# A change to a kernel

A Trainium2 kernel in raw Bass. Each change is traced through the code before it is run; then its result is given, and at the end why.

## The inputs

From the reference program:

~~~python
D_MODEL = 1024
BATCH = 1
SEQ = 2048
DEPTH = 1
CHUNK = 64
Q_BLOCK = 128
N_MIXERS = 3
D_FF = 4 * D_MODEL
EPS = 1e-6
A_HEADS = 8
A_HEAD_DIM = D_MODEL // (2 * A_HEADS)
A_V_DIM = 2 * A_HEAD_DIM
POOL_WINDOWS = (2, 4, 8, 16)
POOL_GROUP = D_MODEL // len(POOL_WINDOWS)
C_HEADS = 8
C_HEAD_DIM = D_MODEL // C_HEADS
C_KV_HEADS = 2
IDX_HEADS = 8
IDX_DIM = 64
TOPK_MAX = 256
C_SPLIT_SIZES = (C_HEADS * C_HEAD_DIM, C_KV_HEADS * C_HEAD_DIM, C_KV_HEADS * C_HEAD_DIM,
                 IDX_HEADS * IDX_DIM, IDX_DIM, IDX_HEADS)
C_IN = sum(C_SPLIT_SIZES)
kernel_name = "hybrid_diffattn_pool_dsa_trunk"
_drawn_inputs = setup_inputs
def setup_inputs(seed: int = 0) -> dict:
    key = jax.random.key(seed)
    ks = jax.random.split(key, 24)
    f32 = jnp.float32
    nA, nB, nC = _n_layers_of(0), _n_layers_of(1), _n_layers_of(2)
    def w(k, shape, fan_in, gain=1.0):
        return jax.random.normal(k, shape, f32) * (gain * fan_in ** -0.5)
    def g(k, shape):
        return 1.0 + 0.02 * jax.random.normal(k, shape, f32)
    def lam(k, shape):
        return 0.1 * jax.random.normal(k, shape, f32)
    return {
        "x": jax.random.normal(ks[0], (BATCH, SEQ, D_MODEL), f32),
        "norm1_g": g(ks[1], (DEPTH, D_MODEL)),
        "norm2_g": g(ks[2], (DEPTH, D_MODEL)),
        "a_w_in": w(ks[3], (nA, D_MODEL, 3 * D_MODEL), D_MODEL),
        "a_q_norm_g": g(ks[4], (nA, A_HEAD_DIM)),
        "a_k_norm_g": g(ks[5], (nA, A_HEAD_DIM)),
        "a_lambda_q1": lam(ks[6], (nA, A_HEAD_DIM)),
        "a_lambda_k1": lam(ks[7], (nA, A_HEAD_DIM)),
        "a_lambda_q2": lam(ks[8], (nA, A_HEAD_DIM)),
        "a_lambda_k2": lam(ks[9], (nA, A_HEAD_DIM)),
        "a_subln_g": g(ks[10], (nA, A_V_DIM)),
        "a_w_out": w(ks[11], (nA, A_HEADS * A_V_DIM, D_MODEL), A_HEADS * A_V_DIM, 0.5),
        "b_w_group": w(ks[12], (nB, len(POOL_WINDOWS), POOL_GROUP, POOL_GROUP), POOL_GROUP),
        "b_scale": g(ks[13], (nB, D_MODEL)),
        "c_w_in": w(ks[14], (nC, D_MODEL, C_IN), D_MODEL),
        "c_q_norm_g": g(ks[15], (nC, C_HEAD_DIM)),
        "c_k_norm_g": g(ks[16], (nC, C_HEAD_DIM)),
        "c_w_out": w(ks[17], (nC, C_HEADS * C_HEAD_DIM, D_MODEL), C_HEADS * C_HEAD_DIM, 0.5),
        "mlp_w1": w(ks[18], (DEPTH, D_MODEL, D_FF), D_MODEL),
        "mlp_w2": w(ks[19], (DEPTH, D_FF, D_MODEL), D_FF, 0.5),
    }
def setup_inputs(seed=0):
    import zlib
    import numpy as np
    out = dict(_drawn_inputs(seed))
    spreads = {}
    factors = {'norm1_g': 3.651,
     'norm2_g': 4.854,
     'a_q_norm_g': 7.743,
     'a_k_norm_g': 6.673,
     'a_lambda_q1': 5.427,
     'a_lambda_k2': 8.0,
     'a_subln_g': 6.43}
    for name, (base, spread) in spreads.items():
        noise = np.random.default_rng([zlib.crc32(name.encode()), seed]).standard_normal(out[name].shape)
        drawn = base * np.exp(spread * noise) if base else spread * noise
        out[name] = __import__('jax').numpy.asarray(drawn.astype(out[name].dtype))
    for name, factor in factors.items():
        out[name] = (out[name] * factor).astype(out[name].dtype)
    return out
~~~

## The kernel

This version passes the check below. Parts that the changes do not touch are left out, as marked.

~~~python
from contextlib import ExitStack
from dataclasses import dataclass
import concourse.bass as bass
from concourse import mybir
F32 = mybir.dt.float32
F32R = mybir.dt.float32r
BF16 = mybir.dt.bfloat16
ACT = mybir.ActivationFunctionType
ALU = mybir.AluOpType
AX = mybir.AxisListType
P = 128
S, D, DFF = 2048, 1024, 4096
H, DH = 8, 64
HD = 2 * DH
# ... lines 15 to 17 left out
BANK = 512
TPB = BANK // P
EPS = 1e-6
SCALE = DH ** -0.5
# ... lines 22 to 26 left out
def banks_of(t):
    return t // TPB + 1
def bank_width(t, bank):
    return min(BANK, (t + 1) * P - bank * BANK)
def pieces_of(t, m):
    nb = banks_of(t)
    if nb == 1:
        return [(0, 1, 2 * m + t % 2)]
    if nb == 2:
        return [(0, 2, 2 * m)]
    if nb == 3:
        wide, narrow = (2, 0) if t % 2 else (0, 2)
        return [(2, 1, narrow + 1), (0, 2, wide)] if m else [(0, 2, wide), (2, 1, narrow)]
    return [(0, 2, 0), (2, 2, 2)]
def piece_keys(t, first, banks):
    return slice(first * BANK, min((first + banks) * BANK, (t + 1) * P))
def count_of(t):
    return len(pieces_of(t, 0))
def own_mask(t):
    return banks_of(t) <= 2
def masks_through(a, m):
    h, t = a // NT, a % NT
    return 2 * (h * sum(own_mask(i) for i in range(NT)) + sum(own_mask(i) for i in range(t))) + m + 1
GROUPS = sum(banks_of(t) for t in range(NT))
PIECES = sum(count_of(t) for t in range(NT))
WIDE = sum(count_of(t) for t in range(NT) if count_of(t) > 1)
def split(a):
    return a // NT, a % NT
def group_count(a, n):
    h, t = split(a)
    return h * GROUPS + sum(banks_of(i) for i in range(t)) + n + 1
def groups_through(a):
    return group_count(a, banks_of(a % NT) - 1)
def piece_count(a, m, k):
    h, t = split(a)
    return 2 * (h * PIECES + sum(count_of(i) for i in range(t))) + m * count_of(t) + k + 1
def scores_through(a):
    return piece_count(a, 1, count_of(a % NT) - 1)
def wide_count(a, m, k):
    h, t = split(a)
    return 2 * (h * WIDE + sum(count_of(i) for i in range(t) if count_of(i) > 1)) + m * count_of(t) + k + 1
def sums_through(a):
    h, t = split(a)
    return h * sum(count_of(i) > 1 for i in range(NT)) + sum(count_of(i) > 1 for i in range(t + 1))
def last_users():
    users, held = {}, {}
    for a in range(H * NT):
        for m in range(2):
            for k, (first, banks, place) in enumerate(pieces_of(a % NT, m)):
                users[a, m, k] = [held[b] for b in range(place, place + banks) if b in held]
                for b in range(place, place + banks):
                    held[b] = (a, m, k)
    return users
LAST_USERS = last_users()
def output_tile(h, j):
    return j - OUT0 if h == H - 1 else -2
def turn_order():
    order = [("qk", n) for n in range(NT - 1)]
    for a in range(H * NT):
        h, j = split(a)
        qk = [("qk", a + NT - 1)] if a + NT - 1 < H * NT else []
        p = [("p", a - 1, n) for n in range(banks_of((a - 1) % NT))] if a else []
# ... lines 89 to 91 left out
        if j >= BIG:
            order += qk + u + p + o
        else:
            order += p[:1] + p[1:2] + u + p[2:] + qk + o
    order += [("u", NT - OUT0 - 1, n) for n in range(2)]
    order += [("p", H * NT - 1, n) for n in range(banks_of(NT - 1))]
# ... lines 98 to 102 left out
TURNS = {what: i for i, what in enumerate(turn_order())}
# ... lines 104 to 136 left out
def attention_engines(nc, ctx, x, norm1_g, w_in, q_g, k_g, lambdas, w_out, sub_g, norm2_g, o_dram, u_dram,
                      h_dram, u_ops, at, banks, mlp):
    def sb(name, shape, dt=F32):
        return ctx.enter_context(nc.sbuf_tensor(name, shape, dt))
    def sem(name):
        return ctx.enter_context(nc.semaphore(name))
    u_ring = at("u_ring", [P, US, 2, KT, P], F32R, 0)
    q_hi = at("q_hi", [P, 2, S], F32R, 64)
    q_lo = at("q_lo", [P, 2, S], F32R, 80)
    k_s = [at("k_s0", [P, 2, S], F32R, 32), at("k_s1", [P, 2, S], F32R, 96)]
# ... lines 147 to 149 left out
    pt_hi = at("pt_hi", [P, 2, BANK], F32R, 152)
    pt_lo = at("pt_lo", [P, 2, BANK], F32R, 156)
# ... lines 152 to 163 left out
    rows = mlp.rows
    qkv = rows[:, 0:6 * HD].rearrange("p (a c) -> p a c", a=2)
    qk_sq = rows[:, 6 * HD:6 * HD + 4 * (DH + 1)].rearrange("p (g d) -> p g d", g=4)
    qk_var = sb("qk_var", [P, 4])
    qk_rs = sb("qk_rs", [P, 4])
    qk_nat = sb("qk_nat", [P, 4, 2, DH])
    ident = sb("ident", [P, P])
    mask_l = sb("mask_l", [P, P], BF16)
    mask_r = sb("mask_r", [P, DH], BF16)
# ... lines 173 to 175 left out
    lam_v = sb("lam_v", [P, 4, DH])
    lam_w = qkv[:, 0, 0:2 * DH].rearrange("p (a d) -> p a d", a=2)
# ... lines 178 to 202 left out
    full = rows[:, 0:D].rearrange("p (n c) -> p n c", n=2)
# ... lines 204 to 206 left out
    def stage(pair, o):
        place = STAGE[pair, o][0]
        if place < 8:
            cols = slice(place // 2 * BANK, (place // 2 + 1) * BANK)
            return (q_hi, q_lo)[place % 2][:, :, cols]
        if place < 11:
            return p_stage[:, place - 8, 2 * BANK:4 * BANK].rearrange("p (k c) -> p k c", k=2)
        return y_stage[:, place - 11, :].rearrange("p (k c) -> p k c", k=2)
    def staged(pair, o, part):
        return stage(pair, o)[:, :, part * 2 * P:(part + 1) * 2 * P]
# ... lines 217 to 220 left out
    scores = banks[:, 0:4, :]
    flat = scores.rearrange("p b c -> p (b c)")
    turn = banks[:, 4:6, :]
    o_acc = banks[:, 6, :]
    proj = banks[:, 7, :]
    g1_loaded = sem("g1_loaded")
    consts_loaded, ident_set, consts_set = sem("consts_loaded"), sem("ident_set"), sem("consts_set")
# ... lines 228 to 241 left out
    q_hi_set, k_hi_set, q_lo_set, k_lo_set = (
        sem("q_hi_set"), sem("k_hi_set"), sem("q_lo_set"), sem("k_lo_set"))
    scored, piece_max, bias_set, exp_done = (
        sem("scored"), sem("piece_max"), sem("bias_set"), sem("exp_done"))
# ... lines 246 to 287 left out
    def low_weights(engine, hp, n):
        engine.wait_ge(w_hi_set, hp * 4 + n + 1)
        engine.tensor_tensor(w_piece(w_lo, n), raw_piece(n), w_piece(w_hi, n).bitcast(F32), ALU.subtract)\
            .then_inc(w_lo_set[n], 1)
    def pe_project(pe, n, half, quarters=(0, 1)):
        hp, j = split(n)
        if quarters[0] == 0:
            if half == 0 and n:
                pe.wait_ge(qkv_kept, n)
            if j == 0:
                for piece in (2 * half, 2 * half + 1):
                    pe.wait_ge(w_lo_set[piece], hp + 1)
            if hp == 0:
                pe.wait_ge(u_lo_set, n + 1)
            else:
                pe.wait_ge(u_loaded[n % US], 16 * ((n - NT) // US + 1))
        u = u_ring[:, n % US]
        for q in quarters:
            for kt in range(half * HALF + q * 2, half * HALF + q * 2 + 2):
                for part, w in ((0, w_hi), (0, w_lo), (1, w_hi)):
                    last = pe.matmul(proj[:, 0:3 * HD], u[:, part, kt, :], w[:, kt, :],
                                     start=(kt == 0 and part == 0 and w is w_hi),
                                     stop=(kt == KT - 1 and part == 1))
        if quarters[-1] == 1:
            last.then_inc(proj_half, 1)
    def act_keep_qkv(act, n):
        act.wait_ge(proj_half, 2 * n + 2)
        if n >= 2:
            act.wait_ge(qk_normed, n - 1)
            act.wait_ge(v_lo_set, n - 1)
        act.activation(qkv[:, n % 2, :], proj[:, 0:3 * HD], ACT.Copy).then_inc(qkv_kept, 1)
    def act_square_qk(act, n):
        act.wait_ge(qkv_kept, n + 1)
        if n:
            act.wait_ge(qk_var_set, n)
        act.activation(qk_sq[:, :, 0:DH], qkv[:, n % 2, 0:2 * HD].rearrange("p (g d) -> p g d", g=4),
                       ACT.Square, scale=DH ** -0.5).then_inc(qk_squared, 1)
    def dve_sum_qk(dve, n):
        dve.wait_ge(qk_squared, n + 1)
        if n:
            dve.wait_ge(qk_rs_set, n)
        dve.tensor_reduce(qk_var[:, :], qk_sq[:, :, :], AX.X, ALU.add).then_inc(qk_var_set, 1)
    def pool_factor_qk(pool, n):
        pool.wait_ge(qk_var_set, n + 1)
        if n:
            pool.wait_ge(qk_normed, n)
        pool.tensor_tensor(qk_rs[:, :], qk_var[:, :], minus_half[:, :], ALU.pow).then_inc(qk_rs_set, 1)
    def pool_norm_qk(pool, n):
        pool.wait_ge(qk_rs_set, n + 1)
        if n:
            pool.wait_ge(qk_turned, n)
        pool.tensor_tensor(
            qk_nat[:, :, :, :],
            qkv[:, n % 2, 0:2 * HD].rearrange("p (g d) -> p g d", g=4).unsqueeze(2)
            .to_broadcast([P, 4, 2, DH]),
            qk_rs[:, :].unsqueeze(2).unsqueeze(3).to_broadcast([P, 4, 2, DH]),
            ALU.mult).then_inc(qk_normed, 1)
    def act_v(act, n):
        hp, j = split(n)
        act.wait_ge(qkv_kept, n + 1)
        if hp >= 2:
            act.wait_ge(pv_done, (hp - 1) * GROUPS)
        act.activation(v_s[hp % 2][:, j, 0:HD], qkv[:, n % 2, 2 * HD:3 * HD], ACT.Copy).then_inc(v_hi_set, 1)
    def low_v(engine, n):
        hp, j = split(n)
        v = v_s[hp % 2]
        engine.wait_ge(v_hi_set, n + 1)
        engine.tensor_tensor(v[:, j, HD:2 * HD], qkv[:, n % 2, 2 * HD:3 * HD],
                             v[:, j, 0:HD].bitcast(F32), ALU.subtract).then_inc(v_lo_set, 1)
    def slot_of(*what):
        return TURNS[what] % 2
    def wait_slot(pe, *what):
        at = TURNS[what]
        if at < 2:
            return
        last = TURN_LIST[at - 2]
        if last[0] == "p":
            pe.wait_ge(pt_lo_set, group_count(last[1], last[2]))
        elif last[0] == "o":
            pe.wait_ge(ot_lo_set, 2 * last[1] + last[2] + 1)
# ... lines 368 to 374 stand in the diff
            pe.wait_ge(u2_lo_set, NP * pair + n + 1)
            pe.wait_ge(u2_kept, 3 * pair + n + 1)
        elif n == 0:
            pe.wait_ge(u2_kept, 3 * pair + 3)
        else:
            pe.wait_ge(u2_sum_set, 4 * pair + 3)
    def pe_turn_qk(pe, n):
        slot = slot_of("qk", n)
        pe.wait_ge(qk_normed, n + 1)
        wait_slot(pe, "qk", n)
        for g in range(4):
            last = pe.transpose(turn[:, slot, g * P:(g + 1) * P],
                                qk_nat[:, g, :, :].rearrange("p a d -> p (a d)"), ident[:, :])
# ... lines 388 to 393 stand in the diff
        act.wait_ge(qk_turned, n + 1)
        if hp:
            act.wait_ge(scored, scores_through(n - NT))
        act.activation(q_hi[:, :, rows], turned(slot, 0), ACT.Copy, scale=g_q[:, :]).then_inc(q_hi_set, 1)
# ... lines 398 to 434 stand in the diff
        keys = piece_keys(t, first, banks)
        piece = flat[:, place * BANK:place * BANK + keys.stop - keys.start]
        dve.wait_ge(scored, piece_count(a, m, k))
        if own_mask(t):
            dve.memset(scores[0:DH, place + banks - 1, bank_width(t, banks - 1) - DH:bank_width(t, banks - 1)],
                       MASKED).then_inc(mask_set, 1)
            dve.wait_ge(mask_set, masks_through(a, m))
        if np == 1:
            dve.tensor_reduce(bias[:, par, m:m + 1], piece, AX.X, ALU.max, negate=True).then_inc(bias_set, 1)
            return
        dve.tensor_reduce(mx[:, m, k:k + 1], piece, AX.X, ALU.max).then_inc(piece_max, 1)
        if k == np - 1:
            dve.wait_ge(piece_max, wide_count(a, m, k))
            dve.tensor_reduce(bias[:, par, m:m + 1], mx[:, m, 0:np], AX.X, ALU.max, negate=True)\
               .then_inc(bias_set, 1)
    def act_exp(act, a, m, k):
        t, par = a % NT, a % 2
        if k == 0:
            act.wait_ge(bias_set, 2 * a + m + 1)
            if a == 0 and m == 0:
                act.wait_ge(u_normed, NT)
                act.wait_ge(u_turned, NT)
            if m == 0 and a >= 2:
                act.wait_ge(p_turned, groups_through(a - 2))
            if m == 1 and a:
                act.wait_ge(combined, a)
            for tile, plane, place in ((BIG, 0, 8), (BIG, 1, 10), (BIG + 1, 0, 9)):
                if a == ALL - NT + tile and m == plane:
                    act.wait_ge(u2_stored[place], 16 * STAGED[place])
        first, banks, place = pieces_of(t, m)[k]
        keys = piece_keys(t, first, banks)
        dst = (p_all[:, par, :] if m == 0 else p1)[:, keys]
        act.activation(dst, flat[:, place * BANK:place * BANK + keys.stop - keys.start], ACT.Exp,
                       bias=bias[:, par, m:m + 1],
                       accum_out=z_part[:, par, m, k:k + 1]).then_inc(exp_done, 1)
    def dve_combine(dve, a):
        t, par, np = a % NT, a % 2, count_of(a % NT)
        dve.wait_ge(exp_done, piece_count(a, 1, np - 1))
        zs = z_part[:, par, :, 0]
        if np > 1:
            if a >= 2:
                dve.wait_ge(z_inverted, a - 1)
            zs = z[:, par, :]
            dve.tensor_reduce(zs, z_part[:, par, :, 0:np], AX.X, ALU.add).then_inc(z_summed, 1)
            dve.wait_ge(z_summed, sums_through(a))
        if a >= 2:
            dve.wait_ge(o_low_set, a - 1)
        dve.reciprocal(rz[:, par, :], zs).then_inc(z_inverted, 1)
        dve.wait_ge(z_inverted, a + 1)
        dve.tensor_scalar(neg_c[:, par:par + 1], zs[:, 0:1], rz[:, par, 1:2], neg_lam[:, :],
                          ALU.mult, ALU.mult).then_inc(c_set, 1)
        dve.wait_ge(c_set, a + 1)
        cols = slice(0, (t + 1) * P)
        dve.scalar_tensor_tensor(p_all[:, par, cols], p1[:, cols], neg_c[:, par:par + 1],
                                 p_all[:, par, cols], ALU.mult, ALU.add).then_inc(combined, 1)
    def pe_turn_p(pe, a, n):
        if n == 0:
            pe.wait_ge(combined, a + 1)
        wait_slot(pe, "p", a, n)
        for c in range(bank_width(a % NT, n) // P):
            at = n * BANK + c * P
            last = pe.transpose(turn[:, slot_of("p", a, n), c * P:(c + 1) * P], p_all[:, a % 2, at:at + P],
                                ident[:, :])
        last.then_inc(p_turned, 1)
    def act_turned_p(act, a, n):
        g, width = group_count(a, n), bank_width(a % NT, n)
        act.wait_ge(p_turned, g)
        if g > 2:
            act.wait_ge(pv_done, g - 2)
        act.activation(pt_hi[:, g % 2, 0:width], turn[:, slot_of("p", a, n), 0:width], ACT.Copy)\
           .then_inc(pt_hi_set, 1)
    def dve_turned_p(dve, a, n):
        g, width = group_count(a, n), bank_width(a % NT, n)
        dve.wait_ge(pt_hi_set, g)
        dve.tensor_tensor(pt_lo[:, g % 2, 0:width], turn[:, slot_of("p", a, n), 0:width],
                          pt_hi[:, g % 2, 0:width].bitcast(F32), ALU.subtract).then_inc(pt_lo_set, 1)
    def pe_values(pe, a, n):
        h, t = split(a)
        g, nb, tiles = group_count(a, n), banks_of(t), bank_width(t, n) // P
        if n == 0 and a:
# ... lines 515 to 518 left out
        for c in range(tiles):
            v = v_s[h % 2][:, n * TPB + c, :]
            pe.matmul(o_acc[:, 0:2 * HD], pt_hi[:, g % 2, c * P:(c + 1) * P], v, start=(n == 0 and c == 0),
                      stop=False, skip_group_check=True)
            last = pe.matmul(o_acc[:, 0:HD], pt_lo[:, g % 2, c * P:(c + 1) * P], v[:, 0:HD], start=False,
                             stop=(n == nb - 1 and c == tiles - 1), skip_group_check=True)
# ... lines 525 to 556 left out
    def store_output(sp, a):
        h, t = split(a)
# ... lines 559 to 572 left out
    def low_w_out(engine, kt):
        engine.wait_ge(w_out_hi_set, kt + 1)
        engine.tensor_tensor(w_out_lo[:, kt, :], w_out_raw[:, kt, :], w_out_hi[:, kt, :].bitcast(F32),
                             ALU.subtract).then_inc(w_out_lo_set, 1)
    def load_o(sp, t):
# ... lines 578 to 585 left out
        cols = slice(0, D if t < NT - 2 else D - HD)
# ... lines 587 to 602 left out
    def pe_turn_o(pe, t):
        pe.wait_ge(o_loaded, 16 * (t + 1))
        for n in range(2):
            wait_slot(pe, "o", t, n)
            for c in range(HALF):
                kt = n * HALF + c
                rows = o_in[:, kt * P:(kt + 1) * P]
                if t >= NT - 2 and kt == KT - 1:
                    pe.wait_ge(o_normed, ALL - NT + t + 1)
                    rows = o_sum[:, t % 2, :]
                last = pe.transpose(turn[:, slot_of("o", t, n), c * P:(c + 1) * P], rows, ident[:, :])
            last.then_inc(o_turned, 1)
    def act_turned_o(act, t):
        for n in range(2):
# ... lines 617 to 619 left out
            act.activation(ot_hi[:, t % 2, n * BANK:(n + 1) * BANK], turn[:, slot_of("o", t, n), :], ACT.Copy,
                           scale=g_o[:, :]).then_inc(ot_hi_set, 1)
    def dve_turned_o(dve, t):
        for n in range(2):
            dve.wait_ge(ot_hi_set, 2 * t + n + 1)
            cols = slice(n * BANK, (n + 1) * BANK)
            dve.scalar_tensor_tensor(ot_lo[:, t % 2, cols], turn[:, slot_of("o", t, n), :], g_o[:, :],
                                     ot_hi[:, t % 2, cols].bitcast(F32), ALU.mult, ALU.subtract)\
               .then_inc(ot_lo_set, 1)
    def product_bank(t, d):
        return proj if t <= NT - OUT0 else scores[:, 2 * (t % 2) + d, :]
    def pe_product(pe, t, d, parts=(0, 1)):
        if parts[0] == 0:
# ... lines 633 to 639 left out
            elif t <= NT - OUT0 + 2:
                pe.wait_ge(exp_done, scores_through(ALL - 1))
            else:
                pe.wait_ge(h_set, 2 * (t - 2) + d + 1)
        cols = slice(d * BANK, (d + 1) * BANK)
        for part in parts:
            for kt in range(part * HALF, part * HALF + HALF):
                for o, w in ((ot_hi, w_out_hi), (ot_hi, w_out_lo), (ot_lo, w_out_hi)):
                    last = pe.matmul(product_bank(t, d)[:, 0:BANK], o[:, t % 2, kt * P:(kt + 1) * P], w[:, kt, cols],
# ... lines 649 to 652 left out
    def dve_residual(dve, t, d):
        part = xh[:, t % 2, d * BANK:(d + 1) * BANK]
        dve.wait_ge(multiplied, 2 * t + d + 1)
        dve.wait_ge(xr_loaded[t % 2], 16 * (t // 2 + 1))
        dve.tensor_tensor(part, product_bank(t, d)[:, 0:BANK], part, ALU.add).then_inc(h_set, 1)
# ... lines 658 to 680 left out
    def u2_bank(t, n):
        return scores[:, n, :] if t == NT - 1 else turn[:, slot_of("u", t, n), :]
# ... lines 683 to 696 left out
    def act_factor(act, t, o):
        pair = t // 2
        place, uses = STAGE[pair, o]
# ... lines 700 to 711 left out
        elif place < 8:
            act.wait_ge(scored, scores_through(ALL - NT + TPB * (place // 2 + 1) - 1))
# ... lines 714 to 743 left out
    def low_factor(dve, t, o):
# ... lines 745 to 749 left out
        dve.tensor_tensor(staged(pair, o, 1), by_k(row), staged(pair, o, 0).bitcast(F32), ALU.subtract)\
           .then_inc(u2_lo_set, 1)
    def dve_turned_u2(dve, t):
# ... lines 753 to 762 left out
        dve.tensor_tensor(sum_row, full[:, 0, :], u2_bank(t, 0), ALU.subtract).then_inc(u2_sum_set, 1)
        dve.wait_ge(u2_turned, 2 * t + 2)
        dve.wait_ge(u2_sum_set, 4 * pair + 1)
        dve.tensor_tensor(full[:, 0, :], u2_bank(t, 1), sum_row, ALU.subtract).then_inc(u2_sum_set, 1)
# ... lines 767 to 771 left out
        dve.tensor_tensor(full[:, 1, :], full[:, 1, :], full[:, 0, :], ALU.subtract).then_inc(u2_sum_set, 1)
# ... lines 773 to 776 left out
    def sync(sp):
# ... lines 778 to 796 left out
        for a in range(ALL):
            h, j = split(a)
# ... lines 799 to 802 left out
            if h == H - 1 and j < 2:
                if j == 0:
                    sp.wait_ge(scored, scores_through(a - 1))
# ... lines 806 to 821 left out
        for t in range(NT - OUT0, NT):
# ... lines 823 to 831 left out
            if t == NT - 3:
                sp.wait_ge(scored, scores_through(ALL - 1))
# ... lines 834 to 843 left out
        for place in (1, 3, 5, 7):
# ... lines 845 to 849 left out
    def gpsimd(pool):
# ... lines 851 to 878 left out
        def small_step(a, n):
            h, j = split(a)
# ... lines 881 to 894 left out
        def big_step(a, n):
            h, j = split(a)
# ... lines 897 to 919 left out
    def scalar(act):
# ... lines 921 to 935 left out
        with nc.allow_non_contiguous_dma("gains and lambdas, once"):
            for half in range(2):
                act.dma_start(g_q_raw[half * DH:(half + 1) * DH, :], q_g.rearrange("a d -> d a"))\
                  .then_inc(consts_loaded, 16)
                act.dma_start(g_k_raw[half * DH:(half + 1) * DH, :], k_g.rearrange("a d -> d a"))\
                  .then_inc(consts_loaded, 16)
            for n, v in enumerate(lambdas):
                act.dma_start(lam_v[:, n, :], v.to_broadcast([P, DH])).then_inc(consts_loaded, 16)
# ... lines 944 to 987 left out
        def small_step(a, n, nb):
            h, j = split(a)
# ... lines 990 to 1018 left out
        def big_step(a, n, nb):
            h, j = split(a)
            t = output_tile(h, j)
            np = count_of(j)
# ... lines 1023 to 1056 left out
        for a in range(ALL):
            nb = banks_of((a - 1) % NT) if a else 0
# ... lines 1059 to 1085 left out
    def vector(dve):
# ... lines 1087 to 1092 left out
        def low_u(j):
            dve.wait_ge(u_hi_set, j + 1)
            dve.tensor_tensor(u_ring[:, j % US, 1].rearrange("p k r -> p (k r)"),
                              flat[:, (j % 2) * D:(j % 2 + 1) * D],
                              u_ring[:, j % US, 0].rearrange("p k r -> p (k r)").bitcast(F32),
                              ALU.subtract).then_inc(u_lo_set, 1)
        def lambdas_and_gains():
# ... lines 1100 to 1106 left out
            dve.tensor_tensor(lam_d[:, :], lam_e[:, 1:2], lam_e[:, 0:1], ALU.subtract).then_inc(lam_step, 1)
            dve.wait_ge(lam_step, 3)
            dve.tensor_scalar(neg_lam[:, :], lam_d[:, :], LAMBDA_INIT, None, ALU.subtract)\
               .then_inc(lam_step, 1)
        dve.memset(qk_sq[:, :, DH:DH + 1], EPS).then_inc(eps_set, 1)
# ... lines 1112 to 1118 left out
        dve.memset(mask_l[:, :], 0.0).then_inc(consts_set, 1)
        dve.memset(mask_r[:, :], 0.0).then_inc(consts_set, 1)
        dve.wait_ge(consts_set, 2)
        dve.memset(mask_l[0:1, 0:DH], 1.0).then_inc(consts_set, 1)
        dve.memset(mask_r[0:1, :], MASKED).then_inc(consts_set, 1)
# ... lines 1124 to 1152 left out
        def small_step(a, n, nb):
            t = output_tile(*split(a))
# ... lines 1155 to 1177 left out
        def big_step(a, n, nb):
            h, j = split(a)
# ... lines 1180 to 1207 left out
        for a in range(ALL):
            nb = banks_of((a - 1) % NT) if a else 0
# ... lines 1210 to 1235 left out
    def tensor(pe):
        def turn_u(j):
# ... lines 1238 to 1240 left out
            for kt in range(KT):
                last = pe.transpose(scores[:, 2 * (j % 2) + kt // TPB, (kt % TPB) * P:(kt % TPB + 1) * P],
# ... lines 1243 to 1254 left out
        def late_values(a):
            nb = banks_of(a % NT)
            return range(nb - (2 if nb == TPB else 1), nb)
# ... lines 1258 to 1278 left out
        def small_step(a, n, nb):
            t = output_tile(*split(a))
# ... lines 1281 to 1302 left out
        def big_step(a, n, nb):
            h, j = split(a)
# ... lines 1305 to 1334 left out
        for a in range(ALL):
            nb = banks_of((a - 1) % NT) if a else 0
# ... lines 1337 to 1342 left out
        last = ALL - 1
# ... lines 1344 to 1366 left out
    last = LastTile(
        turn=lambda pe: pe_turn_u2(pe, NT - 1), wait_rows=lambda engine: engine.wait_ge(u2_lo_set, NP * (NT // 2)),
        act_turned=lambda act: act_turned_u2(act, NT - 1), act_sums=lambda act: act_sums_u2(act, NT - 1),
        dve_turned=lambda dve: dve_turned_u2(dve, NT - 1), dve_sums=lambda dve: dve_sums_u2(dve, NT - 1),
        store=lambda sp: store_u2(sp, NT - 1), all_multiplied=lambda engine: engine.wait_ge(multiplied, 2 * NT),
        wait_normed=lambda engine: engine.wait_ge(u2_normed, NT), wait_turned=lambda engine: engine.wait_ge(u2_turned, 2 * NT),
# ... lines 1373 to 1385 left out
LAST_ADDED = {quarter: p for p, quarter in enumerate(QUARTER_OF_Y)}
# ... lines 1387 to 1411 left out
class Mlp:
    def __init__(self, nc, ctx, at, u_ops, w1):
        def sem(name):
            return ctx.enter_context(nc.semaphore(name))
        self.rows = ctx.enter_context(nc.sbuf_tensor("rows", [P, 6 * HD + 4 * (DH + 1)], F32))
        self.u_ops = u_ops
        self.w1 = w1
        self.u = [at(f"u{n}", [P, TPB, 2, 2, P], F32R, kb) for n, kb in enumerate((96, 104, 112, 64, 72, 80, 88))]
        self.w = [at(f"w{n}", [P, 2, D], F32R, kb) for n, kb in enumerate((120, 128, 136, 160, 168))]
# ... lines 1421 to 1434 left out
    def load_first_w1(self, sp):
        for i, j in ((0, 0), (1, 0), (0, 1), (1, 1)):
            self.load_w1(sp, i, j, slice(j * 2 * P, (j + 1) * 2 * P))
# ... lines 1438 to 1441 left out
    def low_first_w1(self, engine, n):
        engine.wait_ge(self.mlp_w_hi_set, n + 1)
        engine.tensor_tensor(self.w[n][:, 1, :], self.w1_raw[:, n, 0, :], self.w[n][:, 0, :].bitcast(F32),
                             ALU.subtract).then_inc(self.w1_lo_set, 1)
def mlp_engines(nc, ctx, h_dram, w1, w2, out, at, banks, mlp, last_tile):
    def sem(name):
        return ctx.enter_context(nc.semaphore(name))
    y = at("y", [P, CT, D], F32, 0)
    hid = at("hid", [P, FT, CT * P], F32, 32)
    a_hi = at("a_hi", [P, 2, 2, BANK], F32R, 48)
    a_lo = at("a_lo", [P, 2, 2, BANK], F32R, 56)
    first_t1 = at("first_t1", [P, D], F32, 60)
    w2_raw = at("w2_raw", [P, 2, 2, D], F32, 176)
    s2 = at("s2", [P, 2, BANK], F32, 192)
    t1 = mlp.rows[:, 0:D]
    w1_raw = mlp.w1_raw
    def hidden(fh, th):
        return hid[:, 2 * fh:2 * fh + 2, th * BANK:(th + 1) * BANK]
# ... lines 1460 to 1469 left out
    def weight(w, part):
        return mlp.w[slot_of_weight(w)][:, part, :]
# ... lines 1472 to 1481 left out
    rows_of = [r.rearrange("(c i e p) d -> c e p i d", c=CHUNKS, i=TPB, p=P) for r in (h_dram, out)]
# ... lines 1483 to 1502 left out
    def weight_sum(engine, it, layer, name):
# ... lines 1504 to 1529 left out
        engine.tensor_tensor(place, ins[0], ins[1], ALU.subtract).then_inc(t_set[layer], 1)
    def sync(sp):
        def at(value):
            return value if isinstance(value, int) else sp.snap(value)
        def quarter(rows, c, q, tiles):
            th, dh = q
            return rows_of[rows][c, th][:, tiles, dh * BANK:(dh + 1) * BANK]
        def store_y(c, q):
            th, dh = q
            for half in range(2):
                tiles = slice(2 * half, 2 * half + 2)
                sp.wait_ge(y_added, ((c + 1) * NB - 1) * ADDS + 2 * LAST_ADDED[q] + half + 1)
                sp.dma_start(quarter(1, c, q, tiles),
                             y[:, th * TPB + 2 * half:th * TPB + 2 * half + 2, dh * BANK:(dh + 1) * BANK])\
                  .then_inc(y_stored[q], 16)
        def load_y(c, q):
# ... lines 1546 to 1548 left out
            sp.dma_start(y[:, th * TPB:(th + 1) * TPB, dh * BANK:(dh + 1) * BANK], quarter(0, c, q, slice(0, TPB)))\
              .then_inc(y_loaded[q], 16)
        def loads(b, it, chunk, first):
            w1_cols = [bass.ds(at(b * (FT * P) + j * 2 * P), 2 * P) for j in range(2)]
            w2_tiles = [bass.ds(at(b * FT + 2 * i), 2) for i in range(2)]
            def load_w2(i, j):
                sp.dma_start(w2_raw[:, i, j, :].rearrange("p (f c) -> p f c", f=2),
                             w2_view[:, w2_tiles[i], j * BANK:(j + 1) * BANK]).then_inc(w2_loaded[i][j], 16)
# ... lines 1557 to 1563 left out
            if first and chunk:
# ... lines 1565 to 1569 left out
            if first and chunk:
# ... lines 1571 to 1584 left out
            if first and chunk:
# ... lines 1586 to 1599 left out
    def gpsimd(pool):
        def low_w2(it, p):
            w = NP + p
            pool.wait_ge(w_hi_set, it * WEIGHTS + w + 1)
            pool.tensor_tensor(weight(w, 1), full_weight(it, w), weight(w, 0).bitcast(F32), ALU.subtract)\
                .then_inc(w2_lo_set, 1)
        def body(b, it, chunk, first):
# ... lines 1607 to 1623 left out
    def scalar(act):
# ... lines 1625 to 1656 left out
        def keep(it, p, place, func=ACT.Copy):
            wait_product(act, it, p)
            wait(act, a_lo_set, it * NP)
            act.activation(place, banks[:, UP_BANKS[p]:UP_BANKS[p] + 2, :], func).then_inc(kept_set, 1)
# ... lines 1661 to 1668 left out
        def body(b, it, chunk, first):
# ... lines 1670 to 1711 left out
    def vector(dve):
        def low_w1(it, p):
            dve.wait_ge(w_hi_set, it * WEIGHTS + p + 1)
            dve.tensor_tensor(weight(p, 1), full_weight(it, p), weight(p, 0).bitcast(F32), ALU.subtract)\
               .then_inc(w1_lo_set, 1)
        def low_a(it, p):
            dve.wait_ge(a_hi_set, it * NP + p + 1)
            dve.tensor_tensor(a_lo[:, p % 2], FULL_A[p], a_hi[:, p % 2].bitcast(F32), ALU.subtract)\
               .then_inc(a_lo_set, 1)
        def put_together(it, kept, p, place):
            dve.wait_ge(kept_set, it * 4 + kept)
            dve.wait_ge(u_used, it * 2 * NP + 2 * p + 2)
            dve.tensor_tensor(place, banks[:, UP_BANKS[p]:UP_BANKS[p] + 2, :], place, ALU.add).then_inc(summed_set, 1)
        def add(it, p, half):
            th, dh = QUARTER_OF_Y[p]
            tiles = slice(th * TPB + 2 * half, th * TPB + 2 * half + 2)
            part = y[:, tiles, dh * BANK:(dh + 1) * BANK]
# ... lines 1729 to 1734 left out
            dve.tensor_tensor(part, banks[:, at:at + 2, :], part, ALU.add).then_inc(y_added, 1)
        def body(b, it, chunk, first):
# ... lines 1737 to 1759 left out
            dve.tensor_tensor(a11, a11, a21, ALU.subtract).then_inc(s_set, 1)
            dve.wait_ge(s_set, it * 4 + S3)
            dve.tensor_tensor(s2[:, :, :], a22, a11, ALU.subtract).then_inc(s_set, 1)
            low_a(it, 2)
            if first:
                for q in LAST_ADDED:
                    dve.wait_ge(y_loaded[q], 16 * (chunk + 1))
            for p in range(NP):
# ... lines 1768 to 1773 left out
                if p == 0:
# ... lines 1775 to 1777 left out
                    dve.tensor_tensor(a12, a12, s2[:, :, :], ALU.subtract).then_inc(s_set, 1)
# ... lines 1779 to 1781 left out
    def tensor(pe):
        def up(it, p):
# ... lines 1784 to 1796 left out
            w_hi, w_lo = (weight(p, part).rearrange("p (k f) -> p k f", k=HALF) for part in range(2))
            for k2 in range(2):
# ... lines 1799 to 1801 left out
                for f in range(2):
                    for k in range(2):
                        for part, w in ((0, w_hi), (1, w_hi), (0, w_lo)):
                            last = pe.matmul(banks[:, UP_BANKS[p] + f, :],
                                             w[:, 2 * k2 + k, f * P:(f + 1) * P], u[:, :, part, k, :],
                                             start=(STARTS[p] and k2 == 0 and k == 0 and part == 0 and w is w_hi),
                                             stop=(k2 == 1 and k == 1 and w is w_lo), skip_group_check=True)
                last.then_inc(u_used, 1)
        def down(it, p):
# ... lines 1811 to 1820 left out
            b_hi, b_lo = (weight(NP + p, part).rearrange("p (f c) -> p f c", f=2) for part in range(2))
            for half in range(2):
                if p >= 2:
                    pe.wait_ge(y_added, it * ADDS + 2 * (p - 2) + half + 1)
                for t in (2 * half, 2 * half + 1):
                    for f in range(2):
                        for a, b in ((a_hi, b_hi), (a_hi, b_lo), (a_lo, b_hi)):
                            last = pe.matmul(banks[:, DOWN_BANKS[p] + t, :],
                                             a[:, p % 2, f, t * P:(t + 1) * P], b[:, f, :],
                                             start=(STARTS[p] and f == 0 and a is a_hi and b is b_hi),
                                             stop=(f == 1 and a is a_lo), skip_group_check=True)
                last.then_inc(y_done, 1)
        def body(b, it, chunk, first):
# ... lines 1834 to 1841 left out
def build_program(nc, x, norm1_g, norm2_g, a_w_in, a_q_norm_g, a_k_norm_g, a_lambda_q1, a_lambda_k1,
# ... lines 1843 to 1846 left out
    u_ops = nc.dram_tensor("u_factors", [CHUNKS, NP, 2, P, TPB, 4 * P], F32).ap()
    PLACE = 196
    base = -(-nc.sbuf_base // 32) * 32
    with ExitStack() as ctx:
        ctx.enter_context(nc.sbuf_tensor("place", [P, PLACE * 256], F32))
        def at(name, shape, dt, kb):
            return nc.alloc_sbuf_tensor_at(name, shape, dt, offset=base + kb * 1024)
        banks = ctx.enter_context(nc.psum_tensor("banks", [P, 8, BANK], F32))
        mlp = Mlp(nc, ctx, at, u_ops, mlp_w1[0])
        attention, last_tile = attention_engines(
            nc, ctx, x[0], norm1_g, a_w_in[0], a_q_norm_g, a_k_norm_g,
            [a_lambda_q1, a_lambda_k1, a_lambda_q2, a_lambda_k2], a_w_out[0], a_subln_g, norm2_g, o_dram, u_dram,
            h_dram, u_ops, at, banks, mlp)
        mlp_parts = mlp_engines(nc, ctx, h_dram, mlp_w1[0], mlp_w2[0], out[0], at, banks, mlp, last_tile)
# ... lines 1861 to 1897 left out
~~~

## The check

Each version is built for the chip and then run in the instruction-level simulator with its race detector on. The run must end, and the outputs must be finite and agree with the reference within bounds. A version can fail by a data race, a semaphore race, a deadlock, NaN or inf, wrong values, a read of memory that it has not written, or a refusal by the build. The simulator fills memory that was never written with NaN and refuses most reads of bytes that still belong to an earlier tile.

## Change 1, to the kernel above

~~~diff
--- before.py
+++ after.py
@@ -368,7 +368,7 @@
         elif last[0] == "u":
             wait_rows_used(pe, last[1], last[2])
         else:
-            pe.wait_ge(k_lo_set, last[1] + 1)
+            pe.wait_ge(k_lo_set, 2 * (last[1] + 1))
     def wait_rows_used(pe, t, n):
         pair = t // 2
         if t % 2 == 0:
@@ -388,6 +388,8 @@
         last.then_inc(qk_turned, 1)
     def turned(slot, g, rows=slice(0, P)):
         return turn[rows, slot, g * 2 * P:(g + 1) * 2 * P].rearrange("p (m r) -> p m r", m=2)
+    def high_half(m, bank):
+        return slice(DH, P) if (m + bank) % 2 else slice(0, DH)
     def act_turned_qk(act, n):
         hp, j = split(n)
         slot, rows = slot_of("qk", n), slice(j * P, (j + 1) * P)
@@ -398,37 +400,57 @@
         act.activation(k_s[hp % 2][:, :, rows], turned(slot, 1), ACT.Copy).then_inc(k_hi_set, 1)
     def dve_turned_qk(dve, n):
         hp, j = split(n)
-        slot, rows, low = slot_of("qk", n), slice(j * P, (j + 1) * P), slice(DH, P)
+        slot, rows = slot_of("qk", n), slice(j * P, (j + 1) * P)
         k = k_s[hp % 2]
         dve.wait_ge(k_hi_set, n + 1)
         dve.scalar_tensor_tensor(q_lo[:, :, rows], turned(slot, 0), g_q[:, :],
                                  q_hi[:, :, rows].bitcast(F32), ALU.mult, ALU.subtract)\
            .then_inc(q_lo_set, 1)
-        dve.tensor_tensor(k[low, :, rows], turned(slot, 1, low), k[low, :, rows].bitcast(F32), ALU.subtract)\
-           .then_inc(k_lo_set, 1)
+        for m in range(2):
+            low = high_half(m, j // TPB + 1)
+            dve.tensor_tensor(k[low, m, rows], turned(slot, 1, low)[:, m, :], k[low, m, rows].bitcast(F32),
+                              ALU.subtract).then_inc(k_lo_set, 1)
+    def pe_high_scores(pe, a, m, k):
+        h, t = split(a)
+        rows = slice(t * P, (t + 1) * P)
+        first, banks, place = pieces_of(t, m)[k]
+        if LAST_USERS[a, m, k]:
+            pe.wait_ge(exp_done, max(piece_count(*user) for user in LAST_USERS[a, m, k]))
+        for bank in range(first, first + banks):
+            at, width = place + bank - first, bank_width(t, bank)
+            masked = bank == banks_of(t) - 1 and not own_mask(t)
+            if masked:
+                pe.matmul(scores[:, at, width - DH:width], mask_l[:, :], mask_r[:, :],
+                          start=True, stop=False, skip_group_check=True)
+            pe.matmul(scores[:, at, 0:width], q_hi[:, m, rows], k_s[h % 2][:, m, bank * BANK:bank * BANK + width],
+                      start=not masked, stop=False, skip_group_check=True)
+    def pe_low_scores(pe, a, m, k):
+        h, t = split(a)
+        rows = slice(t * P, (t + 1) * P)
+        first, banks, place = pieces_of(t, m)[k]
+        for bank in range(first, first + banks):
+            at, width = place + bank - first, bank_width(t, bank)
+            part = slice(0, P) if banks == 1 and banks_of(t) > 1 else high_half(m, bank)
+            last = pe.matmul(scores[:, at, 0:width], q_lo[part, m, rows],
+                             k_s[h % 2][part, m, bank * BANK:bank * BANK + width],
+                             start=False, stop=True, skip_group_check=True)
+        last.then_inc(scored, 1)
     def pe_scores(pe, a, m):
         h, t = split(a)
         if m == 0:
             if a == 0:
                 pe.wait_ge(u_lo_set, NT)
-            pe.wait_ge(k_lo_set, a + 1)
+            pe.wait_ge(k_lo_set, 2 * (a + 1))
             pe.wait_ge(q_lo_set, a + 1)
-        rows = slice(t * P, (t + 1) * P)
-        for k, (first, banks, place) in enumerate(pieces_of(t, m)):
-            if LAST_USERS[a, m, k]:
-                pe.wait_ge(exp_done, max(piece_count(*user) for user in LAST_USERS[a, m, k]))
-            for bank in range(first, first + banks):
-                at, width = place + bank - first, bank_width(t, bank)
-                keys = slice(bank * BANK, bank * BANK + width)
-                masked = bank == banks_of(t) - 1 and not own_mask(t)
-                if masked:
-                    pe.matmul(scores[:, at, width - DH:width], mask_l[:, :], mask_r[:, :],
-                              start=True, stop=False, skip_group_check=True)
-                pe.matmul(scores[:, at, 0:width], q_hi[:, m, rows], k_s[h % 2][:, m, keys],
-                          start=not masked, stop=False, skip_group_check=True)
-                last = pe.matmul(scores[:, at, 0:width], q_lo[:, m, rows], k_s[h % 2][:, m, keys],
-                                 start=False, stop=True, skip_group_check=True)
-            last.then_inc(scored, 1)
+        if banks_of(t) == 1:
+            pe_high_scores(pe, a, m, 0)
+            if m == 1:
+                pe_low_scores(pe, a, 0, 0)
+                pe_low_scores(pe, a, 1, 0)
+            return
+        for k in range(count_of(t)):
+            pe_high_scores(pe, a, m, k)
+            pe_low_scores(pe, a, m, k)
     def dve_max(dve, a, m, k):
         t, par, np = a % NT, a % 2, count_of(a % NT)
         first, banks, place = pieces_of(t, m)[k]
~~~

### Trace

1. The diff, hunk by hunk.
 - `wait_slot`: the "qk" branch waits `k_lo_set` for `2 * (last[1] + 1)` instead of `last[1] + 1`. It guards a slot of `turn` (banks 4 and 5).
 - New `high_half(m, bank)`: partitions 64-127 if `m + bank` is odd, else 0-63.
 - `dve_turned_qk`: one subtraction over both planes becomes two, one per `m`, with a partition half chosen by `m` and `j // TPB`. `k_lo_set` rises by 2 per tile.
 - New `pe_high_scores` and `pe_low_scores`: score banks 0-3, `exp_done`, `scored`; the low matmul contracts 64 partitions in most cases.
 - `pe_scores`: waits for `2 * (a + 1)`. One-bank tiles delay both low products to the `m == 1` call.

2. Contents of `k_s`. `pe_turn_qk` transposes `qk_nat[:, g, :, :]` as "p a d -> p (a d)", and `pool_norm_qk` broadcasts the 64 values twice, so partitions 0-63 and 64-127 of `turn` carry the same values. ACT copies all 128 rows into `k_s`. DVE then replaces one half with the residual. For j=0: m=0 gives `high_half(0, 1)`, partitions 64-127; m=1 gives `high_half(1, 1)`, sum 2, partitions 0-63. For j=5 (bank 1): m=0 gives `high_half(0, 2)`, 0-63; m=1 gives `high_half(1, 2)`, 64-127. For j=15 (bank 3): m=0 gives `high_half(0, 4)`, 0-63; m=1 gives 64-127. The half left high is always `high_half(m, bank)`, since adding one flips parity. A bank holds four tiles with one `j // TPB`, so the layout is constant across each bank.

3. Does the arithmetic hold? `q_hi` is equal in both halves, so the full contraction gives q_hi·k_hi + q_hi·k_lo whichever half is low. The low matmul takes `high_half(m, bank)` of both operands and gives q_lo·k_hi. The q_lo·k_lo term is dropped, a product of two rounding residuals, far below the retained ones. `q_lo` is written on all partitions by the untouched `scalar_tensor_tensor`. The one-bank piece of a three-bank tile (first=2) uses `slice(0, P)` and keeps all terms. Both forms are right.

4. Operands of the DVE subtraction. `turned(slot, 1, low)[:, m, :]` is [64, 128] in PSUM, `k[low, m, rows]` is [64, 128] in SBUF, and the output is the same SBUF range. There is one PSUM input and one SBUF input, and starts at 0 or 64. The in-place read is of ACT's copy, ordered by `dve.wait_ge(k_hi_set, n + 1)`. The two instructions touch different planes, so neither reads the other's result. No wait between them is needed.

5. Counts of `k_lo_set`. After tile n both increments are in: 2(n+1). DVE is a strict FIFO, and both increments come from it. `pe_scores` for a=0 waits 2, for a=17 waits 36, for a=127 waits 256: the totals through tiles 0, 17 and 127. In `wait_slot` the old target n+1 would have been too early; the new one is met only by the second subtraction, which is the last DVE read of the slot. ACT's reads of that slot precede it through `k_hi_set`. Any further wait on `k_lo_set` would sit in left-out lines, described as untouched; the printed waits are consistent.

6. Are overwrites of `k_s` and `q_lo` still ordered? ACT waits `scored >= scores_through(n - NT)` before `q_hi` and then `k_s`. The final increment of a pair is on the low matmul of m=1, the last PE read. For a one-bank tile, low(0) increments first, then low(1), and MATMULs complete in program order, so all four products are finished at the count.

7. PSUM accumulation. For t=1: high m=0 goes to place 1 with `start=True`, high m=1 to place 3 with `start=True`, then low m=0 to bank 1 and low m=1 to bank 3 with `start=False`. The Trainium skill's PSUM page says a first matmul clears bits over its own bank only, so the second start does not disturb bank 1. For t=9 m=0, bank 2 first gets the mask matmul, then high with `start=False`: the narrow columns add, the others overwrite, then low adds. For t=15, piece (2,2,2) does high bank 2, mask and high bank 3, low bank 2, low bank 3. No group loses its bits.

8. Could two row tiles write one bank at once? That page warns that different row tiles into one bank × quadrant collide. A two-bank piece with m=0 has low bank 0 on partitions 0-63, then low bank 1 on 64-127: different row halves, different banks. For t=2: low m=0 uses 0-63 into bank 0, low m=1 uses 64-127 into bank 2. For t=15, second piece, m=1: bank 2 on 64-127, bank 3 on 0-63. Against the high matmul of the same bank: it contracts all 128 partitions, so it occupies the row groups that the half matmul needs, and the two cannot be in independent row tiles. After the last low comes, within these functions, a full-height matmul. Within one piece no pair of disjoint row tiles shares a bank; from piece to piece the `exp_done` wait in `pe_high_scores` orders the reuse.

9. DVE and ACT against PE. With t=0, `scored` rises after low m=0; DVE memsets and reduces bank 0 while PE writes bank 2. Different banks. In a two-bank piece the increment follows both lows. Reuse is guarded by `exp_done` in `pe_high_scores`, before any write; exp(a, m) follows bias, which follows the maximum and the memset. `pe_low_scores` needs no wait of its own, since nothing else is released onto the bank before `scored`.

10. Can the delayed increment make a cycle? For a with t<4, `scored` for (a,0) now comes only in the `pe_scores(a, 1)` call. High m=1 waits `LAST_USERS[a, 1, 0]`: for a=16, place 2, the last user is (15, 1, 1), an earlier pair; for a=17, place 3, also (15, 1, 1); for a=18, place 2, (16, 1, 0). None is (a, 0, 0), so no self-wait exists here. What PE runs between the two calls lies in left-out lines such as `small_step`. A cycle would need PE there to wait on something, such as `combined` or `pt_lo_set` of a-1, while DVE or ACT stands at the maximum or exp of (a, 0) ahead of it. `act_exp` with m=1 waits `combined >= a`, and combine of a-1 needs only exps of a-1, so the data dependencies alone have no cycle. The queue orders of PE, ACT and DVE are not printed; this stays the one open risk.

11. Scores of the wide tiles. For t≥4 the loop calls high then low per piece, with one `scored` per piece as before: `count_of(15)` is 2, so four increments per pair. One-bank tiles give one per m, two in all. `piece_count` agrees.

12. Weighing. Layout, counts, bank use and accumulation all close. The riskiest new access is the half-height low matmul next to full-height ones in the same bank; it closes because the half-height matmuls of one piece lie in different banks, the full-height one shares their rows, and reuse of a bank waits for `exp_done`. The unresolved risk is a queue-order deadlock around one-bank tiles, for which no printed line gives evidence. The forecast is a pass.

Verdict before the run: it passes the check (chance of passing: 75 in 100).

### Result

The version passed the check. It also gave the right result on a Trainium2 chip.

## Why change 1 passed

A near version failed with a data race:

~~~text
PsumBankConflict: PSUM bank conflict (core 0): PE WRITE(banks) and the earlier Activation READ(banks) both use PSUM bank 5, partitions 0-31, and nothing orders them: the earlier instruction is Activation instruction #136 and engine PE is only synchronized with Activation instructions through #133.
Prior Instruction I-3856 : ACT Activation out=[dt.float32r@k_s0_65_set+1920:[[4096, 128], [2048, 2], [1, 128]]] in=[dt.float32@banks_set+2816:[[4096, 128], [1, 256]], 0, 1, 0] func=ActivationFunctionType.Copy  update:S[k_hi_set]++1
[cut]
~~~

From that version to this one:

~~~diff
--- before.py
+++ after.py
@@ -369,5 +369,5 @@
             wait_rows_used(pe, last[1], last[2])
         else:
-            pe.wait_ge(k_lo_set, last[1] + 1)
+            pe.wait_ge(k_lo_set, 2 * (last[1] + 1))
     def wait_rows_used(pe, t, n):
         pair = t // 2
~~~

The easiest place to break was the reuse of a `turn` slot. `dve_turned_qk` now raises `k_lo_set` twice per tile, so tile n is finished only at 2(n+1). The line `pe.wait_ge(k_lo_set, 2 * (last[1] + 1))` in `wait_slot` asks for exactly that. The second subtraction reaches the count, and DVE had already waited for `k_hi_set`, so ACT's read of the slot is covered too.

The near version kept `last[1] + 1`. Its message names PE writing bank 5 against an ACT read at banks+2816, that is bank 5, column 256, into `k_s0` at +1920. This is the copy `turned(slot, 1)` of tile 15. The old target of 16 is already met after tile 7, while 32 is needed. By the printed order the next user of that slot is likely tile 16's transpose; the message does not name the PE instruction. PE was synchronized with Activation only through #133, and the read was #136.

The rule has two parts. The counting comes from the code. That two engines may not be on one PSUM bank and quadrant unordered comes from the message and from the PSUM page of the Trainium skill, which reports wrong data and an error on hardware. The near version on a chip: not run.

The trace in hindsight. The forecast was right. Step 5 decided it: it recounted 2(n+1), noted that the old target "would have been too early", and tied ACT's reads to `k_hi_set`. One step is false in a detail: step 10 says that the combine of a-1 needs only the exps of a-1, but `dve_combine` also waits `o_low_set`, which for a-1 asks for a-2 increments when a-1 is at least 2. The passing run shows that this extra wait closed no cycle. Step 10 rested on the left-out `small_step` and on unprinted queue orders; the pass settles that doubt in the simulator, and the chip's right result settles it for that run. Step 12 ranked the half-height matmul as the riskiest access, while the near version failed at the slot wait that step 5 had closed. The chip's right result also supports step 3's dropped product.

To carry over. When one instruction that signals a semaphore is split into several, recount every wait on that semaphore, including waits that guard reuse of a PSUM bank and cover another engine's read only through the signalling engine.
